# Hybrid transformer block: windowed attention, cross-attention, bidirectional SSD and MLP

A Trainium2 kernel in Tile, and a series of changes to it. Each change is traced through the code, then its result is given.

The kernel records its instructions through `Program` and replays them in `schedule`, with SBUF held as a few large region tiles that `Memory` cuts into rings and PSUM held as eight banks. `stage1` forms keys, values, queries, cross-attention, the convolved SSD inputs and the per-token step sizes, and parks most of them in DRAM tiles. `stage2` walks 16 chunks of 128 tokens; for each chunk and each of two head groups, `ssd_unit` builds a 128 x 1024 weight tile `fr` from decay exponents, which TensorE forms as products of `sr` and `mv`, and applies it to `xs`. `stage3` does the output projection and an MLP whose block products are taken seven at a time. Reads and writes of overlapping bytes in a region or bank are ordered by tracked dependencies.

## The inputs

The reference program's inputs, by name, type and shape:

~~~text
x: float32 [1, 2048, 1024]
mem: float32 [1, 256, 1024]
norm_mix_w: float32 [1, 1024]
w_in: float32 [1, 1024, 3872]
q_norm_w: float32 [1, 64]
k_norm_w: float32 [1, 64]
attn_sink: float32 [1, 8]
conv_w: float32 [1, 5, 1536]
conv_b: float32 [1, 1536]
dt_bias_f: float32 [1, 16]
dt_bias_b: float32 [1, 16]
a_log_f: float32 [1, 16]
a_log_b: float32 [1, 16]
ssd_d: float32 [1, 16]
ssd_norm_w: float32 [1, 1024]
mem_norm_w: float32 [1, 1024]
w_mem_kv: float32 [1, 1024, 1024]
xq_norm_w: float32 [1, 128]
xk_norm_w: float32 [1, 128]
w_out: float32 [1, 2048, 1024]
norm_mlp_w: float32 [1, 1024]
w_mlp_up: float32 [1, 1024, 4096]
w_mlp_down: float32 [1, 4096, 1024]
~~~

## The kernel

This version passes the check below. Parts that the changes do not touch are left out, as marked.

~~~python
import heapq
import numpy as np
import concourse.bass as bass
import concourse.tile as tile
from concourse import mybir
from concourse.masks import make_identity
from concourse._compat import with_exitstack
F32 = mybir.dt.float32
F32R = mybir.dt.float32r
I32 = mybir.dt.int32
AF = mybir.ActivationFunctionType
ALU = mybir.AluOpType
AX = mybir.AxisListType
PSUM = bass.MemoryType.PSUM
DRAM = bass.MemoryType.DRAM
P = 128
D = 1024
T = 2048
NJ = T // P
KT = D // P
HALF = 1024
HJ = HALF // P
BLK = 512
NFF = 32
NCH = 4
ORDER = (1, 5, 6, 3, 7, 2, 4)
EPS = 1e-6
NEG = -1.0e30
NXC = 12
COLS = (("w_mix", 8), ("w_mem", 8), ("w_mlp", 8), ("w_ssd", 8), ("cw", 60), ("cb", 12), ("sd", 8), ("cos", 128), ("sin", 128))
ROWS = (("qw", 64), ("kw", 64), ("xqw", 128), ("xkw", 128), ("sink", 8), ("dtb", 32), ("al", 32))
NCOL, NROW = sum(n for _, n in COLS), sum(n for _, n in ROWS)
XST_W = 1280
CELL = 32
class View:
    def __init__(self, home, ap):
        self.home, self.ap = home, ap
        self.dtype = ap.dtype
    def __getitem__(self, k):
        return View(self.home, self.ap[k])
    def __getattr__(self, name):
        if name not in ("rearrange", "bitcast", "unsqueeze", "broadcast_to"):
            raise AttributeError(name)
        return lambda *a, **k: View(self.home, getattr(self.ap, name)(*a, **k))
    @property
    def shape(self):
        return self.ap.shape
    @property
    def psum(self):
        return isinstance(self.home, int)
# ... lines 51 to 53 left out
class Program:
    RAW = {"DVE": 130, "ACT": 250, "POOL": 105, "PE": 0, "SP": 0}
    LAT = {("PE", "ACT"): 200, ("PE", "DVE"): 200, ("PE", "POOL"): 225, ("ACT", "DVE"): 145, ("ACT", "PE"): 262,
# ... lines 57 to 72 left out
    def shape(self, n, dt):
        if (n, dt) not in self.blanks:
            self.blanks[n, dt] = self.blank.dram_tensor(f"blank{len(self.blanks)}", [P, n], dt, kind="Internal").ap()
        return self.blanks[n, dt]
    def use(self, region, n, dt, use):
        o = Op()
        o.idx, o.eng, o.dur, o.lat, o.bytes = len(self.ops), "", 0.0, 0, 0
        o.succ, o.ready, o.new, o.end, o.vids = [], 0.0, [], -1.0, ()
        key = (region, use)
        def make():
            self.made[key] = self.pool.tile([P, n], dt, tag=region, name=f"{region}_{use}")
        o.fn, o.args, o.kw = make, (), {}
        old = self.touched.get((region, use - 1), ())
        o.ndep = len(old)
        for i in old:
            self.ops[i].succ.append((o, 150))
        self.touched[key] = set()
        self.makers[key] = o.idx
        self.ops.append(o)
        return View(key, self.shape(n, dt))
    def psum(self):
        self.nvid += 1
        return View(self.nvid, self.bank0)
# ... lines 96 to 129 left out
    def free(x):
        n = 1
        for d in (x.ap.ap if isinstance(x, View) else x.ap)[1:]:
            n *= d[1]
        return n
    def cost(self, eng, name, args, kw, aps):
        n = max(self.free(args[0] if args else kw["out"]), 1)
        isap = lambda x: isinstance(x, (View, bass.AP))
# ... lines 138 to 156 left out
        return 475
    def add(self, eng, fn, name, args, kw):
        o = Op()
        o.idx, o.eng, o.fn, o.args, o.kw = len(self.ops), eng, fn, args, kw
# ... lines 161 to 179 left out
        def dep(i, lat):
            if deps.get(i, -1) < lat:
                deps[i] = lat
# ... lines 183 to 311 left out
    def schedule(self):
        self.plan()
        order, bank, ops = self.order, self.bank, self.ops
        tiles = [self.ppool.tile([P, 512], F32, name=f"bank{b}", tag=f"bank{b}") for b in range(self.nbanks)]
        def fix(x):
            if not isinstance(x, View):
                return x
            t = tiles[bank[x.home]] if x.psum else self.made[x.home]
            ap = bass.AP(tensor=t.tensor, offset=x.ap.offset, ap=x.ap.ap)
            return ap if ap.dtype == x.dtype else ap.bitcast(x.dtype)
# ... lines 322 to 326 left out
    def __init__(self, prog, real, eng):
        self._p, self._r, self._e = prog, real, eng
    def __getattr__(self, name):
        fn = getattr(self._r, name)
        return lambda *a, **k: self._p.add(self._e, fn, name, a, k)
class Memory:
    def __init__(self, prog):
        self.prog, self.tags, self.count, self.uses, self.size = prog, {}, {}, {}, {}
    def use(self, region, dt, **tags):
        size = {t: -(-n // CELL) * CELL for t, (n, _) in tags.items()}
        total = sum(size[t] * b for t, (_, b) in tags.items())
        k = self.uses[region] = self.uses.get(region, -1) + 1
        self.size[region] = max(self.size.get(region, 0), total)
        v = self.prog.use(region, total, dt, k)
        at = 0
        for t, (_, b) in tags.items():
            self.tags[t] = (v, at, size[t], b, dt)
            self.count[t] = 0
            at += size[t] * b
    def tile(self, shape, dt, tag):
        v, at, n, k, held = self.tags[tag]
        i = self.count[tag]
        self.count[tag] += 1
        need = int(np.prod(shape[1:]))
        assert need <= n and dt == held, (tag, need, n, dt)
        at += (i % k) * n
        v = v[:shape[0], at:at + need]
        axes = "abcde"[:len(shape) - 1]
        if len(axes) > 1:
            v = v.rearrange("p (%s) -> p %s" % (" ".join(axes), " ".join(axes)), **dict(zip(axes, shape[1:])))
        return v
class Hybrid:
    def __init__(self, ctx, tc, a):
        self.ctx, self.tc, self.a = ctx, tc, a
        sb = ctx.enter_context(tc.tile_pool(name="sb", bufs=1))
        pp = ctx.enter_context(tc.tile_pool(name="pp", bufs=1, space=PSUM))
        self.nc = Program(tc, sb, pp, 8)
        self.mem = Memory(self.nc)
    def load(self, out, in_):
        return self.nc.sync.dma_start(out, in_)
    def store(self, out, in_):
        return self.nc.sync.dma_start(out, in_)
    def split(self, hi, lo, src, scale=None, pool=False):
        nc = self.nc
        if scale is None:
            nc.scalar.copy(hi, src)
            (nc.gpsimd if pool else nc.vector).tensor_tensor(lo, src, hi.bitcast(F32), ALU.subtract)
        else:
            nc.scalar.activation(hi, src, AF.Copy, scale=scale)
            nc.vector.scalar_tensor_tensor(lo, src, scale, hi.bitcast(F32), ALU.mult, ALU.subtract)
    def weights(self, pool, src, shape, pre="w", gp=False):
        nw = int(np.prod(shape))
        raw = pool.tile([P, 1024], F32, "raw" if pre == "w" else pre + "r")
        hi = pool.tile([P, 1024], F32R, pre + "h")
        lo = pool.tile([P, 1024], F32R, pre + "l")
        self.load(raw[:, :nw], src)
        self.split(hi[:, :nw], lo[:, :nw], raw[:, :nw], pool=gp)
        v = lambda t: t[:, :nw].rearrange("p (a b) -> p a b", a=shape[0])
        return v(hi), v(lo)
    def rsqrt(self, pool, v, n):
        nc = self.nc
        y = pool.tile([P, 32], F32, "nr_y")[:, :n]
        h = pool.tile([P, 32], F32, "nr_h")[:, :n]
        t = pool.tile([P, 32], F32, "nr_t")[:, :n]
        nc.vector.tensor_scalar(y.bitcast(I32), v.bitcast(I32), -0.5, 1597463007.0, ALU.mult, ALU.add)
        nc.vector.tensor_scalar(h, v, -0.5, None, ALU.mult)
        for _ in range(3):
            nc.vector.tensor_tensor(t, y, y, ALU.mult)
            nc.vector.tensor_tensor(t, t, h, ALU.mult)
            nc.vector.scalar_tensor_tensor(y, t, 1.5, y, ALU.add, ALU.mult)
        return y
    def ps(self):
        return self.nc.psum()
    def constants(self):
# ... lines 401 to 405 left out
        def c(name, shape):
            return self.mem.tile([P] + shape, F32, "c_" + name)
# ... lines 408 to 426 left out
        def cut(t, table, name, shape=None):
            at = sum(n for k, n in table[:[k for k, _ in table].index(name)])
            v = t[:, at:at + dict(table)[name]]
            return v.rearrange("p (a b) -> p a b", a=shape[0]) if shape else v
# ... lines 431 to 435 left out
        self.qw, self.kw, self.xqw, self.xkw, self.sink, self.dtb, self.al = (
            cut(rows, ROWS, n) for n in ("qw", "kw", "xqw", "xkw", "sink", "dtb", "al"))
        self.r1 = c("r1", [NJ])
        self.dt = c("dt", [NJ, 32])
        self.acs = c("acs", [NJ, 32])
        self.wst = c("wst", [NJ, 32])
        self.dec = c("dec", [NJ, 32])
        self.ssg = c("ssg", [NJ, 2])
        self.edge = c("edge", [NXC, 4])
        self.negA = c("negA", [32])
        yield
        self.load(rows, a["rows"].rearrange("(o n) -> o n", o=1).broadcast_to([P, NROW]))
        nc.vector.tensor_scalar(self.qw, self.qw, 0.125, None, ALU.mult)
        nc.scalar.activation(self.negA, self.al, AF.Exp)
        nc.vector.tensor_scalar(self.negA, self.negA, -1.0, None, ALU.mult)
        yield
    def memory(self):
        m = self.mem
        m.use("small", F32, nr_y=(32, 3), nr_h=(32, 3), nr_t=(32, 3), nr_v=(32, 3), xmx=(32, 2), xsm=(32, 2),
              amx=(32, 3), ang=(32, 3), asm=(32, 3), aes=(32, 3), rm=(32, 1), s2=(32, 2))
    def memory1(self):
        m = self.mem
        for i, (h, l) in enumerate((("X0", "X1"), ("X2", "X3"))):
            m.use(h, F32R, **{f"xh{k}": (1024, 1) for k in range(4 * i, 4 * i + 4)})
            m.use(l, F32R, **{f"xl{k}": (1024, 1) for k in range(4 * i, 4 * i + 4)})
        m.use("W0", F32R, wh=(1024, 4))
        m.use("W1", F32R, wl=(1024, 4))
        m.use("A0", F32R, kmh=(1024, 1), kml=(1024, 1), xqh=(512, 1), xql=(512, 1), kt=(512, 1), ko=(512, 1))
        m.use("A1", F32R, qt=(1024, 1), qs=(1024, 1), mh=(512, 2), ml=(512, 2))
        m.use("B", F32, pre=(1030, 2), cacc=(1026, 2), stg=(1024, 2), tm=(512, 3), bbt=(256, 2))
        m.use("Z", F32, raw=(1024, 2), rrow=(1024, 1), vd=(160, 1), kk=(128, 1), rp_u=(128, 1))
        m.use("C", F32, state=(1024, 2), vm=(1024, 1), rp_w=(128, 1))
    def memory2(self):
        m = self.mem
        m.use("X0", F32R, zxh=(512, 8))
        m.use("X1", F32R, zxl=(512, 8))
        m.use("A0", F32R, zwh=(1024, 2), zwl=(1024, 2))
        m.use("Z", F32, zwr=(1024, 1), zraw=(512, 2), zrow=(512, 1), zt=(512, 2))
        m.use("A1", F32R, mv=(1024, 1), sr=(P, 1), sel=(P, 3), qs=(512, 2), kw=(768, 2))
        m.use("X2", F32, xb=(1536, 2), y=(512, 2))
        m.use("X3", F32, ap=(1536, 2), ysq=(512, 1), ao=(256, 2))
        m.use("W0", F32, fr=(1024, 2), bk=(1024, 2))
        m.use("W1", F32, pb=(1024, 2), ee=(1024, 2))
        m.use("B", F32, xs=(1280, 2), zj=(1024, 2), sf0=(512, 2), sf1=(512, 2), xw=(512, 2), cu=(128, 1))
        m.use("C", F32, apT=(1536, 1), vw=(192, 2), th=(512, 2))
    def memory3(self):
        m = self.mem
        for i, (h, l) in enumerate((("X0", "X1"), ("A0", "A1"), ("X2", "X3"), ("W0", "W1"))):
            m.use(h, F32R, **{f"woh{i}": (1024, 4)})
            m.use(l, F32R, **{f"wol{i}": (1024, 4)})
        m.use("Z", F32, raw=(1024, 3))
        m.use("B", F32, row=(1024, 4), xn=(1024, 3), ar=(512, 2))
        m.use("C", F32, mb=(512, 6))
        m.use("E", F32R, ms=(1024, 3))
        m.use("late", F32R, ah=(512, 4), al=(512, 4))
    def memory4(self):
# ... lines 492 to 494 left out
        m.use("A0", F32, wr0=(1024, 4))
        m.use("A1", F32, wr1=(1024, 4))
        m.use("X2", F32R, wh=(1024, 4))
        m.use("X3", F32R, wl=(1024, 4))
        m.use("W0", F32, u0=(2048, 2))
        m.use("W1", F32, u1=(2048, 2))
        m.use("Z", F32, ws=(1024, 3))
# ... lines 502 to 505 left out
    def scratch(self):
        dp = self.ctx.enter_context(self.tc.tile_pool(name="dram", bufs=1, space=DRAM))
        d = lambda name, shape, dt=F32: dp.tile(shape, dt, name=name, tag=name)
        self.r_d = d("r_d", [T])
        self.xbc_d = d("xbc_d", [NJ, P, NXC, P])
        self.xst_d = d("xst_d", [NJ, P, XST_W])
        self.v_d = d("v_d", [NJ, P, P])
        self.k_d = d("k_d", [P, 4, T])
        self.q_d = d("q_d", [NJ, P, 8 * P])
        self.row_d = d("row_d", [NJ, 2, 2, 8, 2, P])
        self.srow_d = d("srow_d", [NJ, 2, 2, 8, 3, P])
        self.erow_d = d("erow_d", [NJ, 2, 2, 8, P])
        self.pb_d = d("pb_d", [NJ, P, D])
        self.z_d = d("z_d", [NJ, P, 8, P])
        self.mix_d = d("mix_d", [NJ, P, 16, P])
        self.x1_d = d("x1_d", [T, D])
        self.xc_d = d("xc_d", [2, 8, 2, 4, P, BLK])
    def bcast(self, ap, shape):
        return ap.unsqueeze(2).broadcast_to(shape)
    def over(self, ap, n):
        return ap.unsqueeze(1).broadcast_to([P, n, ap.shape[1]])
    def head_norm(self, pool, ps, nh, hd, r, w, out):
        nc = self.nc
        v3 = lambda t: t.rearrange("p (h d) -> p h d", h=nh)
        sq = pool.tile([P, 512], F32, "tm")[:, :nh * hd]
        nc.scalar.activation(sq, ps, AF.Square, scale=r)
        v = pool.tile([P, 16], F32, "nr_v")[:, :nh]
        nc.vector.reduce_sum(v, v3(sq), axis=AX.X)
        nc.vector.tensor_scalar(v, v, 1.0 / hd, EPS, ALU.mult, ALU.add)
        rs = self.rsqrt(pool, v, nh)
        nc.vector.tensor_scalar(rs, rs, r, None, ALU.mult)
        nc.vector.tensor_tensor(v3(out), v3(ps), self.over(w, nh), ALU.mult)
        nc.gpsimd.tensor_tensor(v3(out), v3(out), self.bcast(rs, [P, nh, hd]), ALU.mult)
    def rope(self, pool, t, nh, j):
        nc = self.nc
        tv = t.rearrange("p (h d) -> p h d", h=nh)
        pair = tv[:, :, 0:16].rearrange("p h (b e) -> p h b e", b=2)
        u = pool.tile([P, 8, 2, 8], F32, "rp_u")[:, :nh]
        w = pool.tile([P, 8, 2, 8], F32, "rp_w")[:, :nh]
        full = lambda x: x.unsqueeze(1).unsqueeze(1).broadcast_to([P, nh, 2, 8])
        nc.gpsimd.tensor_tensor(u, pair, full(self.cos[:, j, :]), ALU.mult)
        nc.gpsimd.tensor_tensor(w, pair, full(self.sin[:, j, :]), ALU.mult)
        nc.gpsimd.tensor_tensor(tv[:, :, 0:8], u[:, :, 0, :], w[:, :, 1, :], ALU.subtract)
        nc.gpsimd.tensor_tensor(tv[:, :, 8:16], u[:, :, 1, :], w[:, :, 0, :], ALU.add)
    def mm3(self, out, sh, sl, mh, ml, first, last):
        mm = self.nc.tensor.matmul
        mm(out, sh, mh, start=first, stop=False)
        mm(out, sh, ml, start=False, stop=False)
        mm(out, sl, mh, start=False, stop=last)
    def mem_kv(self, pool):
        nc, a = self.nc, self.a
        rm = self.mem.tile([P, 2], F32, "rm")
        for m in range(2):
            raw = pool.tile([P, 1024], F32, "stg")
# ... lines 560 to 563 left out
        self.kmh = pool.tile([P, 4, 256], F32R, "kmh")
        self.kml = pool.tile([P, 4, 256], F32R, "kml")
        self.vm = pool.tile([P, 2, 512], F32, "vm")
        ps = [[self.ps() for _ in range(2)] for _ in range(2)]
        for g in range(4):
            raw = pool.tile([P, BLK], F32, "stg")
            self.load(raw, a["mem_T"][g // 2][:, (g % 2) * BLK:(g % 2 + 1) * BLK])
            mh = pool.tile([P, BLK], F32R, "mh")
            ml = pool.tile([P, BLK], F32R, "ml")
# ... lines 573 to 582 left out
        for half in range(2):
            for m in range(2):
# ... lines 585 to 587 left out
                km = pool.tile([P, 512], F32, "tm")
# ... lines 589 to 594 left out
    def kv_products(self, pool, t0, tts, w, ps):
# ... lines 596 to 601 left out
        for k in range(KT):
# ... lines 603 to 606 left out
            if len(self.xh) <= k:
                raw = pool.tile([P, 1024], F32, rings[k])
                self.load(raw, a["xT"][k, :, t0:t0 + HALF])
                h = pool.tile([P, 1024], F32R, f"xh{k}")
                l = pool.tile([P, 1024], F32R, f"xl{k}")
# ... lines 612 to 617 left out
    def kv_park(self, pool, ps, tts):
        buf = pool.tile([P, D], F32, "state")
        for i, tt in enumerate(tts):
            v = buf[:, i * 288:(i + 1) * 288]
            self.nc.scalar.copy(v, ps[tt][:, :288])
            ps[tt] = v
    def x_square(self, pool, j):
        ring = "raw" if j < HJ else ("pre", "pre", "stg", "stg", "raw", "raw", "pre", "pre")[j - HJ]
        raw = pool.tile([P, 1024], F32, ring)
        self.load(raw, self.a["x"][j * P:(j + 1) * P, :])
        self.nc.scalar.activation(raw, raw, AF.Square, accum_out=self.r1[:, j:j + 1])
    def x_stats(self, pool, t0):
# ... lines 630 to 634 left out
        self.r_row = pool.tile([P, HALF], F32, "rrow")
        diag = pool.tile([P, HALF], F32, "vm" if t0 else "stg")
# ... lines 637 to 644 left out
    def xbc_col(self, pool, t0, c, w=None):
# ... lines 646 to 648 left out
        pre = pool.tile([P, 1030], F32, "pre")
# ... lines 650 to 670 left out
        acc = pool.tile([P, 1026], F32, "cacc")[:, :n]
# ... lines 672 to 689 left out
        st = pool.tile([P, 1024], F32, "stg")
# ... lines 691 to 699 left out
    def mid_tile(self, pool):
        nc = self.nc
        for b in range(2):
            src = pool.tile([P, 640], F32, "pre")
            self.load(src.rearrange("p (c t) -> p c t", c=5), self.xbc_d[HJ][:, b * 5:b * 5 + 5, :])
            dst = pool.tile([P, 640], F32, "stg")
# ... lines 706 to 710 left out
            self.store(self.xst_d[HJ][:, b * 640:(b + 1) * 640], dst)
    def tm_weights(self, pool, src, ngroups, per, width, w):
        for g in range(ngroups):
            n = min(per, KT - g * per)
            wh, wl = self.weights(pool, src[g][:, :n * width], (n, width), gp=True)
            w += [(wh[:, i, :], wl[:, i, :]) for i in range(n)]
    def tm_product(self, ps, tt, w):
        s = slice(tt * P, (tt + 1) * P)
        for k in range(KT):
            self.mm3(ps, self.xh[k][:, s], self.xl[k][:, s], w[k][0], w[k][1], k == 0, k == KT - 1)
    def kvdt_tile(self, pool, t0, tt, ps):
# ... lines 722 to 724 left out
        vd = pool.tile([P, 160], F32, "vd")
# ... lines 726 to 728 left out
        kk = pool.tile([P, P], F32, "kk")
        self.head_norm(pool, ps[:, 0:P], 2, 64, r, self.kw, kk)
        self.rope(pool, kk, 2, j)
        kt = pool.tile([P, 2, 2, 2, 64], F32R, "kt")
# ... lines 733 to 739 left out
        for i in range(4):
            nc.tensor.transpose(pt[:, i * P:(i + 1) * P], ktv[:, i, :], self.ident)
        ko = pool.tile([P, 4, P], F32R, "ko")
        nc.scalar.copy(ko, pt.rearrange("p (i t) -> p i t", i=4))
        self.store(self.k_d[:, :, j * P:(j + 1) * P], ko.bitcast(F32))
    def dt_half(self, pool, t0):
        nc = self.nc
        j0 = t0 // P
        js = slice(j0, j0 + HJ)
        x = self.dt[:, js, :]
        buf = pool.tile([P, 1024], F32, "stg")
        e, s, q, p = (buf[:, i * 256:(i + 1) * 256].rearrange("p (j h) -> p j h", j=HJ) for i in range(4))
        nc.scalar.activation(e, x, AF.Abs)
        nc.scalar.activation(e, e, AF.Exp, scale=-1.0)
        nc.vector.tensor_scalar(s, e, 2.0, None, ALU.add)
        nc.vector.reciprocal(s, s)
# ... lines 756 to 760 left out
        nc.vector.scalar_tensor_tensor(p, p, 1.0, s, ALU.add, ALU.mult)
        nc.vector.tensor_scalar(e, x, 0.0, None, ALU.max)
        nc.vector.scalar_tensor_tensor(x, p, 2.0, e, ALU.mult, ALU.add)
        nc.vector.tensor_tensor(e, x, self.over(self.negA, HJ), ALU.mult)
        ps = self.ps()
        pv = ps.rearrange("p (x j h) -> p x j h", x=2, j=HJ)
        acs = self.acs[:, js, :]
        for d, tri in ((0, self.triU), (1, self.triL)):
            nc.tensor.matmul(pv[:, 0, :, d * 16:d * 16 + 16], tri, e[:, :, d * 16:d * 16 + 16], start=True, stop=True)
        nc.tensor.matmul(pv[:, 1], self.ones, e, start=True, stop=True)
        nc.vector.tensor_copy(acs, pv[:, 0])
        nc.vector.tensor_tensor(q, pv[:, 1], acs, ALU.subtract)
        nc.scalar.activation(q, q, AF.Exp)
        nc.vector.tensor_tensor(self.wst[:, js, :], q, x, ALU.mult)
        nc.scalar.activation(self.dec[:, js, :], pv[:, 1], AF.Exp)
        nc.vector.tensor_scalar(p, x, 1e-37, None, ALU.max)
        nc.scalar.activation(p, p, AF.Ln)
        nc.vector.tensor_tensor(s, acs, p, ALU.subtract)
        nc.vector.tensor_tensor(e, acs, s, ALU.subtract)
        nc.vector.tensor_tensor(e, e, p, ALU.subtract)
        for b in range(2):
            ab = acs[:, b * 4:b * 4 + 4, :].rearrange("p j (d g c u) -> p j d g c u", d=2, g=2, u=2)
            jj = slice(j0 + b * 4, j0 + b * 4 + 4)
            heads = pool.tile([P, 3, P], F32, "tm")
            by_pair = pool.tile([P, 4, 2, 2, 2, 4], F32, "tm")
            for g in range(2):
                for n, v in enumerate((acs, s, e)):
                    t = heads[:, n, :].rearrange("p (j g d h) -> p j g d h", j=4, g=2, d=2)
                    nc.vector.tensor_copy(t[:, :, g], v[:, b * 4:b * 4 + 4, :].rearrange("p j (d g h) -> p j d g h", d=2, g=2)[:, :, :, g])
                for u in range(2):
                    nc.vector.tensor_copy(by_pair[:, :, g, u], ab[:, :, :, g, :, u])
            pt, pe = self.ps(), self.ps()
            for n in range(3):
                nc.tensor.transpose(pt[:, n * P:(n + 1) * P], heads[:, n, :], self.ident)
            nc.tensor.transpose(pe[:, :P], by_pair.rearrange("p j g u d c -> p (j g u d c)"), self.ident)
            hi, lo = pool.tile([P, 3 * P], F32R, "xqh"), pool.tile([P, 2 * P], F32R, "xql")
            er = pool.tile([P, P], F32, "tm")
            nc.scalar.copy(hi, pt[:, :3 * P])
            nc.vector.tensor_tensor(lo, pt[:, :2 * P], hi[:, :2 * P].bitcast(F32), ALU.subtract)
            nc.scalar.activation(er, pe[:, :P], AF.Exp)
            rows = lambda t, i: t[jj, :, :, :, i, :].rearrange("j g d h t -> (j g d h) t")
            for at, n, t in ((self.row_d, 0, hi[:, :P]), (self.row_d, 1, lo[:, :P]), (self.srow_d, 0, hi[:, P:2 * P]),
                             (self.srow_d, 1, lo[:, P:]), (self.srow_d, 2, hi[:, 2 * P:])):
                self.store(rows(at, n), t.bitcast(F32))
            self.store(self.erow_d[jj].rearrange("j g u x t -> (j g u x) t"), er)
    def q_tile(self, pool, t0, tt, w):
        nc = self.nc
        j = t0 // P + tt
        ps = self.ps()
        self.tm_product(ps, tt, w)
        q = pool.tile([P, 512], F32, "tm")
        self.head_norm(pool, ps, 8, 64, self.r1[:, j:j + 1], self.qw, q)
        self.rope(pool, q, 8, j)
        qt = pool.tile([P, 1024], F32R, "qt")
        qv = qt.rearrange("p (h x d) -> p h x d", h=8, x=2)
        q3 = q.rearrange("p (h d) -> p h d", h=8)
        self.split(qv[:, :, 0, :], qv[:, :, 1, :], q3)
        qs = pool.tile([P, 1024], F32R, "qs")
        for b in range(2):
            pt = self.ps()
            for i in range(4):
                h = b * 4 + i
                nc.tensor.transpose(pt[:, i * P:(i + 1) * P], qt[:, h * P:(h + 1) * P].bitcast(F32), self.ident)
            nc.scalar.copy(qs[:, b * BLK:(b + 1) * BLK], pt)
        self.store(self.q_d[j], qs.bitcast(F32))
    def xattn_tile(self, pool, t0, tt, w):
        nc = self.nc
# ... lines 828 to 831 left out
        q = pool.tile([P, 512], F32, "tm")
        self.head_norm(pool, ps, 4, P, self.r1[:, j:j + 1], self.xqw, q)
        pt = self.ps()
        for h in range(4):
            nc.tensor.transpose(pt[:, h * P:(h + 1) * P], q[:, h * P:(h + 1) * P], self.ident)
        qh = pool.tile([P, 512], F32R, "xqh")
        ql = pool.tile([P, 512], F32R, "xql")
        self.split(qh, ql, pt)
        mx = self.mem.tile([P, 4], F32, "xmx")
        sm = self.mem.tile([P, 4], F32, "xsm")
        pr = pool.tile([P, 1024], F32, "pre")
# ... lines 843 to 858 left out
        pT = pool.tile([P, 1024], F32, "cacc")
# ... lines 860 to 869 left out
        xo = pool.tile([P, 512], F32, "tm")
        nc.scalar.copy(xo, po)
        self.store(self.mix_d[j][:, 4:8, :], xo.rearrange("p (h t) -> p h t", h=4))
    def state_step(self, pool, j, d, xs, bt, tag):
        nc = self.nc
        hs = slice(d * 16, d * 16 + 16)
        xw = pool.tile([P, 1024], F32, tag)
        v3 = lambda t: t.rearrange("p (h d) -> p h d", d=64)
        nc.gpsimd.tensor_tensor(v3(xw), v3(xs), self.bcast(self.wst[:, j, hs], [P, 16, 64]), ALU.mult)
        new = pool.tile([P, D], F32, "state")
# ... lines 880 to 886 left out
    def back_chunk(self, pool, j):
        if j:
            xs = pool.tile([P, 1024], F32, "stg")
            self.load(xs, self.xst_d[j][:, 0:1024])
            bt = pool.tile([P, 256], F32, "bbt")
            self.load(bt, self.xst_d[j][:, 1024:1280])
        if j < NJ - 1:
            self.store(self.pb_d[j], self.sb)
        if j:
            self.state_step(pool, j, 1, xs, bt, "stg")
    def stage1(self):
# ... lines 898 to 902 left out
        self.sb = pool.tile([P, D], F32, "state")
# ... lines 904 to 946 left out
    def z_block(self, pool, b):
        nc, a = self.nc, self.a
        self.zxh, self.zxl = [], []
        for k in range(KT):
            raw = pool.tile([P, BLK], F32, "zraw")
            self.load(raw, a["xT"][k, :, b * BLK:(b + 1) * BLK])
            h = pool.tile([P, BLK], F32R, "zxh")
            l = pool.tile([P, BLK], F32R, "zxl")
# ... lines 955 to 957 left out
        self.z_row = pool.tile([P, BLK], F32, "zrow")
        self.load(self.z_row, self.r_d[b * BLK:(b + 1) * BLK].rearrange("(o n) -> o n", o=1).broadcast_to([P, BLK]))
    def z_first(self, pool):
        self.zxh, self.zxl = [h[:, :BLK] for h in self.xh], [l[:, :BLK] for l in self.xl]
        self.z_row = self.r_row[:, :BLK]
        for c in range(8):
            self.z_col(pool, 0, c, self.z_weights(pool, c, "w"), "tm")
    def z_weights(self, pool, c, pre="zw"):
        return self.weights(pool, self.a["w_z"][c], (KT, P), pre)
    def z_col(self, pool, b, c, w, out="zt"):
# ... lines 968 to 976 left out
        zt = pool.tile([P, BLK], F32, out)
        nc.vector.scalar_tensor_tensor(zt, ps, 0.5, row, ALU.mult, ALU.mult)
        self.store(self.z_d[b * 4:b * 4 + 4, :, c, :].rearrange("j p t -> p j t"), zt.rearrange("p (j t) -> p j t", j=4))
    def att_load(self, pool, j, kv):
        lo, hi = max(j - 1, 0), min(j + 1, NJ - 1)
        n = hi - lo + 1
        qs = pool.tile([P, 4, P], F32R, "qs")
        self.load(qs.bitcast(F32).rearrange("p h t -> p (h t)"), self.q_d[j][:, kv * BLK:(kv + 1) * BLK])
        kk = pool.tile([P, 2, 3 * P], F32R, "kw")
        self.load(kk[:, :, :n * P].bitcast(F32), self.k_d[:, kv * 2:kv * 2 + 2, lo * P:(hi + 1) * P])
        vv = pool.tile([P, 3, 64], F32, "vw")
        self.load(vv[:, :n, :], self.v_d[lo:hi + 1, :, kv * 64:kv * 64 + 64].rearrange("j t c -> t j c"))
        return n, lo - j + 1, qs, kk, vv
    def att_unit(self, pool, j, kv):
# ... lines 991 to 993 left out
        pr = pool.tile([P, 4, 3 * P], F32, "ap")[:, :, :w]
        mx = self.mem.tile([P, 4], F32, "amx")
        ng = self.mem.tile([P, 4], F32, "ang")
        sm = self.mem.tile([P, 4], F32, "asm")
        es = self.mem.tile([P, 4], F32, "aes")
# ... lines 999 to 1009 left out
        for i in range(4):
            nc.scalar.activation(pr[:, i, :], pr[:, i, :], AF.Exp, bias=ng[:, i:i + 1], accum_out=sm[:, i:i + 1])
        nc.vector.tensor_tensor(sm, sm, es, ALU.add)
        nc.vector.reciprocal(sm, sm)
        for i in range(4):
            nc.scalar.activation(pr[:, i, :], pr[:, i, :], AF.Copy, scale=sm[:, i:i + 1])
        pT = pool.tile([P, 3, 512], F32, "apT")
        for blk in range(n):
            pt = self.ps()
            for i in range(4):
                o = (i % 2) * 2 + i // 2
                nc.tensor.transpose(pt[:, o * P:(o + 1) * P], pr[:, i, blk * P:(blk + 1) * P], self.ident)
            nc.scalar.copy(pT[:, blk, :], pt)
        po = self.ps()
        for half in range(2):
# ... lines 1025 to 1027 left out
        ao = pool.tile([P, 256], F32, "ao")
        nc.scalar.copy(ao, po[:, :256])
        self.store(self.mix_d[j][:, kv * 2:kv * 2 + 2, :], ao.rearrange("p (c t) -> p c t", c=2))
    def ssd_load(self, pool, j):
        xb = pool.tile([P, NXC, P], F32, "xb")
        self.load(xb, self.xbc_d[j])
        xs = pool.tile([P, XST_W], F32, "xs")
        self.load(xs, self.xst_d[j])
        pb = pool.tile([P, D], F32, "pb")
        if j < NJ - 1:
            self.load(pb, self.pb_d[j])
        zj = pool.tile([P, 8, P], F32, "zj")
        self.load(zj, self.z_d[j])
        return xb, xs, pb, zj
    def ssd_unit(self, pool, j, g, ld):
        nc = self.nc
        if g == 0:
            ld.append(self.ssd_load(pool, j))
        hf = slice(g * 8, g * 8 + 8)
        t = lambda tag, n=1024: pool.tile([P, n], F32, tag)
        mv, sr = self.mv, self.sr
        for d in range(2):
            o = 64 * g + 32 * d
            self.load(mv[o:o + 2].bitcast(F32).rearrange("p (h t) -> p h t", h=8), self.row_d[j, g, d].rearrange("h l t -> l h t"))
            self.load(sr[o + 2:o + 26].bitcast(F32), self.srow_d[j, g, d].rearrange("h l t -> (h l) t"))
        ee = t("ee")
        for u in range(2):
            self.load(ee[u * 64:u * 64 + 64], self.erow_d[j, g, u].rearrange("(o x) t -> o (x t)", o=1).broadcast_to([64, 1024]))
        ef, eb = ee[:, :BLK], ee[:, BLK:]
        xb, xs, pb, zj = ld[0]
        zg = zj[:, g * 4:g * 4 + 4, :].rearrange("p c t -> p (c t)")
        th = t("th", 512)
        nc.scalar.activation(th, zg, AF.Tanh)
        nc.vector.scalar_tensor_tensor(th, th, 1.0, zg, ALU.add, ALU.mult)
        bT, cT = xb[:, 8 + g, :], xb[:, 10 + g, :]
        pc = self.ps()
        nc.tensor.matmul(pc[:, :P], bT, cT, start=True, stop=True)
        fr, bk = t("fr"), t("bk")
        q4 = lambda x: x.rearrange("p (h l) -> p h l", h=4)
        ident, *masks = self.sel
        for q in range(2):
            s = slice(q * BLK, (q + 1) * BLK)
            for d, to in ((0, fr), (1, bk)):
                pp = self.ps()
                o = 64 * g + 32 * d
                nc.tensor.matmul(pp, sr[o:o + 26], mv[o:o + 26, s], start=True, stop=False)
                nc.tensor.matmul(pp, ident, self.over(masks[d], 4), start=False, stop=True)
                nc.scalar.activation(to[:, s], pp, AF.Exp)
            nc.gpsimd.tensor_tensor(fr[:, s], fr[:, s], bk[:, s], ALU.add)
            nc.vector.tensor_tensor(q4(fr[:, s]), q4(fr[:, s]), self.over(pc[:, :P], 4), ALU.mult)
        xw = t("xw", 512)
        v3 = lambda x: x.rearrange("p (h d) -> p h d", d=64)
        gs = slice(g * BLK, (g + 1) * BLK)
        nc.gpsimd.tensor_tensor(v3(xw), v3(xs[:, gs]), self.bcast(self.wst[:, j, hf], [P, 8, 64]), ALU.mult)
        st = self.sf[g]
        pf = self.ps()
        pq = self.ps()
        for c in range(4):
            o = slice(c * P, (c + 1) * P)
            i = slice(g * BLK + c * P, g * BLK + (c + 1) * P)
            if j:
                nc.tensor.matmul(pf[:, o], st[:, o], cT, start=True, stop=True)
            if j < NJ - 1:
                nc.tensor.matmul(pq[:, o], pb[:, i], cT, start=True, stop=True)
        pd = self.ps()
        for h in range(8):
            u, c = h % 2, h // 2
            nc.tensor.matmul(pd[u * 64:u * 64 + 64, c * P:(c + 1) * P], xs[:, g * BLK + h * 64:g * BLK + h * 64 + 64],
                             fr[:, h * P:(h + 1) * P], start=True, stop=True)
        pn = self.ps()
        if j < NJ - 1:
            nc.tensor.matmul(pn, xs[:, 1024 + g * P:1024 + (g + 1) * P], xw, start=True, stop=True)
        if j:
            nc.vector.tensor_tensor(ef, ef, pf, ALU.mult)
        if j < NJ - 1:
            nc.vector.tensor_tensor(eb, eb, pq, ALU.mult)
            new = pool.tile([P, BLK], F32, f"sf{g}")
            nc.gpsimd.tensor_tensor(v3(new), v3(st), self.bcast(self.dec[:, j, hf], [P, 8, 64]), ALU.mult)
            nc.vector.tensor_tensor(new, new, pn, ALU.add)
            self.sf[g] = new
        if 0 < j < NJ - 1:
            nc.gpsimd.tensor_tensor(ef, ef, eb, ALU.add)
        y = t("y", 512)
        for c in range(4):
            o = slice(c * P, (c + 1) * P)
            nc.vector.scalar_tensor_tensor(y[:, o], xb[:, g * 4 + c, :], self.sd[:, g * 4 + c:g * 4 + c + 1], pd[:, o],
                                           ALU.mult, ALU.add)
        nc.gpsimd.tensor_tensor(y, y, ef if j else eb, ALU.add)
        y3 = y.rearrange("p (c l) -> p c l", c=4)
        nc.vector.tensor_tensor(y, y, th, ALU.mult)
        sq = t("ysq", 512)
        nc.scalar.activation(sq, y, AF.Square)
        nc.gpsimd.tensor_tensor(sq[:, :256], sq[:, :256], sq[:, 256:], ALU.add)
        nc.gpsimd.tensor_tensor(sq[:, :P], sq[:, :P], sq[:, P:256], ALU.add)
        self.store(self.mix_d[j][:, 8 + g * 4:12 + g * 4, :], y3)
        pg = self.ps()
        nc.tensor.matmul(pg[:, 0:1], sq[:, :P], self.ones[:, 0:1], start=True, stop=True)
        nc.vector.tensor_copy(self.ssg[:, j, g:g + 1], pg[:, 0:1])
    def stage2(self):
# ... lines 1127 to 1129 left out
        self.mv, self.sr = pool.tile([P, 1024], F32R, "mv"), pool.tile([P, P], F32R, "sr")
        for t, raw, o in ((self.sr, pool.tile([P, P], F32, "cu"), 1024), (self.mv, pool.tile([P, 1024], F32, "fr"), 0)):
            self.load(raw, self.a["pick"][:, o:o + raw.shape[1]])
            nc.scalar.copy(t, raw)
        self.sel = [pool.tile([P, P], F32R, "sel") for _ in range(3)]
        for t, src in zip(self.sel, (self.ident, self.mask[:, :P], self.mask[:, 2 * P:])):
            nc.scalar.copy(t, src)
        self.sf = []
        for g in range(2):
            st = pool.tile([P, BLK], F32, f"sf{g}")
# ... lines 1140 to 1142 left out
        for b in range(4):
            if b < 3:
                self.z_block(pool, b + 1)
            for jj in range(4):
                j = b * 4 + jj
                ls = []
                for g in range(2):
                    c = jj * 2 + g
                    if b < 3 and (b, c) != (2, 7):
                        zw.append(self.z_weights(pool, (c + 1) % 8))
# ... lines 1153 to 1156 left out
    def out_weights(self, pool, k):
        raw = pool.tile([P, D], F32, "raw")
        hi = pool.tile([P, D], F32R, f"woh{k // 4}")
        lo = pool.tile([P, D], F32R, f"wol{k // 4}")
        self.load(raw, self.a["w_out"][k])
        self.split(hi, lo, raw, self.w_ssd[:, k - 8:k - 7] if k >= 8 else None)
        return hi, lo
    def out_pair(self, pool, tts, w, later):
        nc = self.nc
        mm = nc.tensor.matmul
        acc = []
        for tt in tts:
            t = pool.tile([P, D], F32, "row")
            self.load(t, self.a["x"][tt * P:(tt + 1) * P, :])
            acc.append(t)
        for grp in range(4):
            a = []
            for tt in tts:
                raw = pool.tile([P, BLK], F32, "ar")
                hi = pool.tile([P, BLK], F32R, "ah")
                lo = pool.tile([P, BLK], F32R, "al")
# ... lines 1178 to 1208 left out
    def mid(self, pool, h, i, tts, acc):
        nc = self.nc
        s2 = self.mem.tile([P, 2], F32, "s2")
        xn = []
        for n, tt in enumerate(tts):
            self.store(self.x1_d[tt * P:(tt + 1) * P, :], acc[n])
            t = pool.tile([P, D], F32, "xn")
# ... lines 1216 to 1222 left out
        for kh in range(2):
            for n in range(2):
# ... lines 1225 to 1228 left out
                blk[kh, n] = pool.tile([P, BLK], F32, "mb")
# ... lines 1230 to 1232 left out
        tmp = [pool.tile([P, BLK], F32, "mb")]
        for m in ORDER:
            src = self.right(m, blk, tmp).rearrange("p (a k t) -> p a k t", a=2, k=2)
            st = pool.tile([P, 2, 2, 2, P], F32R, "ms")
# ... lines 1237 to 1291 left out
    def hilo(self, pool, src, tag):
        hi = pool.tile([P, 1024], F32R, tag + "h")
        lo = pool.tile([P, 1024], F32R, tag + "l")
        self.split(hi, lo, src)
        return hi, lo
    def weight_side(self, pool, w, side):
        raw, s = {}, {}
        order = ((0, 0), (1, 0), (1, 1), (0, 1)) if side == self.left else ((0, 0), (0, 1), (1, 1), (1, 0))
        for n, ij in enumerate(order):
            for p in range(2):
                t = pool.tile([P, 1024], F32, "wr0" if n < 2 else "wr1")
                self.load(t, w[ij[0], ij[1], p])
                raw.setdefault(p, {})[ij] = t
        for p in range(2):
            s[p] = [pool.tile([P, 1024], F32, "ws")]
        return lambda m, p: self.hilo(pool, side(m, raw[p], s[p]), "w")
    def mlp_up(self, pool, h, c):
        nc = self.nc
        u = {ij: pool.tile([P, 4, BLK], F32, f"u{n // 2}") for n, ij in enumerate(((0, 0), (1, 1), (0, 1), (1, 0)))}
        make = self.weight_side(pool, self.a["w_up"][c], self.left)
        def left(m, p):
            return [t.rearrange("p (f k m) -> p f k m", f=4, k=2) for t in make(m, p)]
        def right(m, p):
            x = pool.tile([P, 4, 2, 2, P], F32R, f"xr{p}")
            self.load(x.bitcast(F32).rearrange("p i h k t -> p i (h k t)"), self.xc_d[h, m, p].rearrange("i p c -> p i c"))
            return [[x[:, :, l, k, :] for k in range(2)] for l in range(2)]
# ... lines 1318 to 1331 left out
    def mlp_down(self, pool, h, c, u, acc, out):
        nc = self.nc
        make = self.weight_side(pool, self.a["w_down"][c], self.right)
        s = [[pool.tile([P, 1024], F32, "us")] for _ in range(2)]
        a = [{(j, i): u[i, j].rearrange("p f t -> p (f t)")[:, p * 1024:(p + 1) * 1024] for i in range(2) for j in range(2)}
             for p in range(2)]
        def left(m, p):
            return [t.rearrange("p (k t m) -> p t k m", k=2, t=4) for t in self.hilo(pool, self.left(m, a[p], s[p]), "u")]
        def right(m, p):
            return [[t[:, k * BLK:(k + 1) * BLK] for k in range(2)] for t in make(m, p)]
        def evac(m, t, ps):
            i, j = {1: (0, 0), 2: (0, 0), 5: (1, 1), 7: (1, 1), 6: (0, 1), 3: (0, 1), 4: (1, 0)}[m]
            o = acc[i * 4 + t][:, j * BLK:(j + 1) * BLK]
            nc.vector.tensor_tensor(o, o, ps, ALU.add)
            if c == NCH - 1 and m in (2, 3, 7, 4):
                r = h * HALF + (i * 4 + t) * P
                self.store(out[r:r + P, j * BLK:(j + 1) * BLK], o)
        self.seven(left, right, evac)
    def stage3(self, out):
# ... lines 1351 to 1365 left out
        for h in range(2):
            acc = []
            for tt in range(HJ):
                t = pool.tile([P, D], F32, "acc")
# ... lines 1370 to 1375 left out
def hybrid_kernel(ctx, tc, a, out):
    k = Hybrid(ctx, tc, a)
    k.scratch()
    k.memory()
    k.stage1()
    k.stage2()
    k.stage3(out)
    k.nc.schedule()
def kernel(**inputs):
# ... lines 1385 to 1388 left out
    for name, v in layouts(inputs).items():
        arrays[f"in_{name}_dram"] = v
        a[name] = nc.dram_tensor(f"in_{name}_dram", v.shape, mybir.dt.from_np(v.dtype), kind="ExternalInput").ap()
    out = nc.dram_tensor("out_0_dram", (T, D), F32, kind="ExternalOutput").ap()
# ... lines 1393 to 1396 left out
def layouts(inp):
# ... lines 1398 to 1404 left out
    o["mem_T"] = c(mem.T.reshape(2, 4, P, 256).transpose(0, 2, 1, 3)).reshape(2, P, 1024)
    rows = [f[n][0] for n in ("q_norm_w", "k_norm_w", "xq_norm_w", "xk_norm_w", "attn_sink", "dt_bias_f", "dt_bias_b",
                              "a_log_f", "a_log_b")]
    o["rows"] = np.concatenate(rows)
    w = f["w_in"][0]
    cols = np.cumsum([0, 512, 128, 128, 1024, 1536, 32, 512])
    sec = [w[:, cols[i]:cols[i + 1]] for i in range(7)]
    def stationary(m):
        n = m.shape[1] // P
        return c(m.reshape(KT, P, n, P).transpose(2, 1, 0, 3)).reshape(n, P, KT * P)
    def moving(m, per):
        k, n = m.shape[0] // P, m.shape[1]
        g = -(-k // per)
        z = np.zeros((g * per, P, n), m.dtype)
        z[:k] = m.reshape(k, P, n)
        return c(z.reshape(g, per, P, n).transpose(0, 2, 1, 3)).reshape(g, P, per * n)
# ... lines 1421 to 1432 left out
    o["w_down"] = c(down.transpose(0, 1, 5, 2, 4, 3, 6)).reshape(NCH, 2, 2, 2, P, 1024)
    pick = np.zeros((4, 32, 1024 + P), np.float32)
    pick[:, :2, 1024:] = 1.0
    for h in range(8):
        pick[:, 2 + 3 * h:5 + 3 * h, h * P:(h + 1) * P] = -1.0
    o["pick"] = pick.reshape(P, 1024 + P)
    inv = np.power(np.float32(500000.0), -np.arange(0, 16, 2, dtype=np.float32) / np.float32(16))
    ang = (np.arange(T, dtype=np.float32)[:, None] * inv[None, :].astype(np.float32)).astype(np.float32)
    tab = lambda t: c(t.astype(np.float32).reshape(NJ, P, 8).transpose(1, 0, 2))
    cols = [f[n][0].reshape(8, P).T for n in ("norm_mix_w", "mem_norm_w", "norm_mlp_w", "ssd_norm_w")]
    cols += [f["conv_w"][0].T.reshape(NXC, P, 5).transpose(1, 0, 2), f["conv_b"][0].reshape(NXC, P).T,
# ... lines 1444 to 1447 left out
~~~

## The check

Each version is built for the chip and then run in the instruction-level simulator with its race detector on. The run must end, and the outputs must be finite and agree with the reference within bounds. A version can fail by a data race (a PSUM bank conflict among them), a semaphore race, a deadlock, NaN or inf, wrong values, a read of memory that it has not written, or a refusal by the build. The simulator fills memory that was never written with NaN and refuses most reads of bytes that still belong to an earlier tile. Tile gives a tile its slot at its first write; tiles of one tag take their slots in the order in which the code first writes them, while other ready work may be reordered; a deadlock over slots is found when the kernel is built.

## Change 1, to the kernel above

~~~diff
--- before.py
+++ after.py
@@ -512,8 +512,7 @@
         self.v_d = d("v_d", [NJ, P, P])
         self.k_d = d("k_d", [P, 4, T])
         self.q_d = d("q_d", [NJ, P, 8 * P])
-        self.row_d = d("row_d", [NJ, 2, 2, 8, 2, P])
-        self.srow_d = d("srow_d", [NJ, 2, 2, 8, 3, P])
+        self.row_d = d("row_d", [2, NJ, 2, 2, 8, 2, P])
         self.erow_d = d("erow_d", [NJ, 2, 2, 8, P])
         self.pb_d = d("pb_d", [NJ, P, D])
         self.z_d = d("z_d", [NJ, P, 8, P])
@@ -776,32 +775,28 @@
         nc.vector.tensor_scalar(p, x, 1e-37, None, ALU.max)
         nc.scalar.activation(p, p, AF.Ln)
         nc.vector.tensor_tensor(s, acs, p, ALU.subtract)
-        nc.vector.tensor_tensor(e, acs, s, ALU.subtract)
-        nc.vector.tensor_tensor(e, e, p, ALU.subtract)
         for b in range(2):
             ab = acs[:, b * 4:b * 4 + 4, :].rearrange("p j (d g c u) -> p j d g c u", d=2, g=2, u=2)
             jj = slice(j0 + b * 4, j0 + b * 4 + 4)
-            heads = pool.tile([P, 3, P], F32, "tm")
+            heads = [pool.tile([P, 4, 2, 2, 8], F32, "tm") for _ in range(2)]
             by_pair = pool.tile([P, 4, 2, 2, 2, 4], F32, "tm")
             for g in range(2):
-                for n, v in enumerate((acs, s, e)):
-                    t = heads[:, n, :].rearrange("p (j g d h) -> p j g d h", j=4, g=2, d=2)
+                for v, t in zip((acs, s), heads):
                     nc.vector.tensor_copy(t[:, :, g], v[:, b * 4:b * 4 + 4, :].rearrange("p j (d g h) -> p j d g h", d=2, g=2)[:, :, :, g])
                 for u in range(2):
                     nc.vector.tensor_copy(by_pair[:, :, g, u], ab[:, :, :, g, :, u])
             pt, pe = self.ps(), self.ps()
-            for n in range(3):
-                nc.tensor.transpose(pt[:, n * P:(n + 1) * P], heads[:, n, :], self.ident)
+            for n, t in enumerate(heads):
+                nc.tensor.transpose(pt[:, n * P:(n + 1) * P], t.rearrange("p j g d h -> p (j g d h)"), self.ident)
             nc.tensor.transpose(pe[:, :P], by_pair.rearrange("p j g u d c -> p (j g u d c)"), self.ident)
-            hi, lo = pool.tile([P, 3 * P], F32R, "xqh"), pool.tile([P, 2 * P], F32R, "xql")
+            hi, lo = pool.tile([P, 2 * P], F32R, "xqh"), pool.tile([P, 2 * P], F32R, "xql")
             er = pool.tile([P, P], F32, "tm")
-            nc.scalar.copy(hi, pt[:, :3 * P])
-            nc.vector.tensor_tensor(lo, pt[:, :2 * P], hi[:, :2 * P].bitcast(F32), ALU.subtract)
+            self.split(hi, lo, pt[:, :2 * P])
             nc.scalar.activation(er, pe[:, :P], AF.Exp)
-            rows = lambda t, i: t[jj, :, :, :, i, :].rearrange("j g d h t -> (j g d h) t")
-            for at, n, t in ((self.row_d, 0, hi[:, :P]), (self.row_d, 1, lo[:, :P]), (self.srow_d, 0, hi[:, P:2 * P]),
-                             (self.srow_d, 1, lo[:, P:]), (self.srow_d, 2, hi[:, 2 * P:])):
-                self.store(rows(at, n), t.bitcast(F32))
+            for i, t in enumerate((hi, lo)):
+                for n in range(2):
+                    self.store(self.row_d[n, jj, :, :, :, i, :].rearrange("j g d h t -> (j g d h) t"),
+                               t[:, n * P:(n + 1) * P].bitcast(F32))
             self.store(self.erow_d[jj].rearrange("j g u x t -> (j g u x) t"), er)
     def q_tile(self, pool, t0, tt, w):
         nc = self.nc
@@ -1048,8 +1043,8 @@
         mv, sr = self.mv, self.sr
         for d in range(2):
             o = 64 * g + 32 * d
-            self.load(mv[o:o + 2].bitcast(F32).rearrange("p (h t) -> p h t", h=8), self.row_d[j, g, d].rearrange("h l t -> l h t"))
-            self.load(sr[o + 2:o + 26].bitcast(F32), self.srow_d[j, g, d].rearrange("h l t -> (h l) t"))
+            self.load(mv[o:o + 2].bitcast(F32).rearrange("p (h t) -> p h t", h=8), self.row_d[0, j, g, d].rearrange("h l t -> l h t"))
+            self.load(sr[o + 2:o + 18].bitcast(F32), self.row_d[1, j, g, d].rearrange("h l t -> (h l) t"))
         ee = t("ee")
         for u in range(2):
             self.load(ee[u * 64:u * 64 + 64], self.erow_d[j, g, u].rearrange("(o x) t -> o (x t)", o=1).broadcast_to([64, 1024]))
@@ -1070,7 +1065,7 @@
             for d, to in ((0, fr), (1, bk)):
                 pp = self.ps()
                 o = 64 * g + 32 * d
-                nc.tensor.matmul(pp, sr[o:o + 26], mv[o:o + 26, s], start=True, stop=False)
+                nc.tensor.matmul(pp, sr[o:o + 18], mv[o:o + 18, s], start=True, stop=False)
                 nc.tensor.matmul(pp, ident, self.over(masks[d], 4), start=False, stop=True)
                 nc.scalar.activation(to[:, s], pp, AF.Exp)
             nc.gpsimd.tensor_tensor(fr[:, s], fr[:, s], bk[:, s], ALU.add)
@@ -1434,7 +1429,7 @@
     pick = np.zeros((4, 32, 1024 + P), np.float32)
     pick[:, :2, 1024:] = 1.0
     for h in range(8):
-        pick[:, 2 + 3 * h:5 + 3 * h, h * P:(h + 1) * P] = -1.0
+        pick[:, 2 + 2 * h:4 + 2 * h, h * P:(h + 1) * P] = -1.0
     o["pick"] = pick.reshape(P, 1024 + P)
     inv = np.power(np.float32(500000.0), -np.arange(0, 16, 2, dtype=np.float32) / np.float32(16))
     ang = (np.arange(T, dtype=np.float32)[:, None] * inv[None, :].astype(np.float32)).astype(np.float32)
~~~

The third row per head is removed: `row_d` now carries `acs` and `s` as hi/lo pairs, `srow_d` goes, and the contraction shrinks from 26 partitions to 18. Two things are to be checked: whether the hi and lo rows of `s` alone keep the exponent accurate enough, and whether the "tm" ring of three slots serves the four tiles taken per `b`.

`nc.vector.tensor_tensor(s, acs, p, ALU.subtract)` rounds once, by at most half a unit in the last place: 2^-16 for |s| between 256 and 512. `acs` is itself an fp32 sum copied from PSUM, rounded at the same scale. `self.split` gives a `hi` and a `lo` row for each. The rows of `s` go to index 1 of `row_d`, 16 of them land on `sr[o + 2:o + 18]`, and `pick` puts -1.0 on rows `2 + 2 * h` and `3 + 2 * h`, the last being row 17. The exponent therefore remains `acs(t) - s` to fp32 rounding, and Exp turns that small absolute error into an equally small relative one.

With `tm=(512, 3)`, two `heads` tiles and `by_pair` fill three slots and `er` returns to the first. Slots are only columns of one region tile, by `at += (i % k) * n`, so nothing waits for a free slot. The transpose reading `heads[0]` is recorded before the activation writing `er`, and the overlap orders them. In the next `b`, `by_pair` takes `er`'s columns after the `erow_d` store's read.

Verdict: it passes the check.

Result: the version passed the check.

## Change 2, on top of change 1

This one passes the check and is taken as given; a later change starts from it.

~~~diff
--- before.py
+++ after.py
@@ -1054,6 +1054,16 @@
         th = t("th", 512)
         nc.scalar.activation(th, zg, AF.Tanh)
         nc.vector.scalar_tensor_tensor(th, th, 1.0, zg, ALU.add, ALU.mult)
+        fr = t("fr")
+        for q in range(2):
+            s = slice(q * BLK, (q + 1) * BLK)
+            pp = [self.ps(), self.ps()]
+            for d in range(2):
+                o = 64 * g + 32 * d
+                nc.tensor.matmul(pp[d], sr[o:o + 18], mv[o:o + 18, s], start=True, stop=True)
+            nc.scalar.copy(fr[:, s], pp[1])
+            nc.vector.tensor_tensor(fr[:, s], pp[0], fr[:, s], ALU.min)
+            nc.scalar.activation(fr[:, s], fr[:, s], AF.Exp)
         bT, cT = xb[:, 8 + g, :], xb[:, 10 + g, :]
         pc = self.ps()
         nc.tensor.matmul(pc[:, :P], bT, cT, start=True, stop=True)
~~~

## Change 3, to the kernel above

~~~diff
--- before.py
+++ after.py
@@ -1070,7 +1070,7 @@
             for d, to in ((0, fr), (1, bk)):
                 pp = self.ps()
                 o = 64 * g + 32 * d
-                nc.tensor.matmul(pp, sr[o:o + 26], mv[o:o + 26, s], start=True, stop=False)
+                nc.tensor.matmul(pp, sr[o:o + 18], mv[o:o + 18, s], start=True, stop=False)
                 nc.tensor.matmul(pp, ident, self.over(masks[d], 4), start=False, stop=True)
                 nc.scalar.activation(to[:, s], pp, AF.Exp)
             nc.gpsimd.tensor_tensor(fr[:, s], fr[:, s], bk[:, s], ALU.add)
@@ -1434,7 +1434,7 @@
     pick = np.zeros((4, 32, 1024 + P), np.float32)
     pick[:, :2, 1024:] = 1.0
     for h in range(8):
-        pick[:, 2 + 3 * h:5 + 3 * h, h * P:(h + 1) * P] = -1.0
+        pick[:, 2 + 2 * h:4 + 2 * h, h * P:(h + 1) * P] = -1.0
     o["pick"] = pick.reshape(P, 1024 + P)
     inv = np.power(np.float32(500000.0), -np.arange(0, 16, 2, dtype=np.float32) / np.float32(16))
     ang = (np.arange(T, dtype=np.float32)[:, None] * inv[None, :].astype(np.float32)).astype(np.float32)
~~~

The decay matmul in `ssd_unit` now contracts 18 partitions instead of 26, and `pick` places -1.0 on two rows per head instead of three. Two things are to be checked: whether rows `2 + 2h` and `3 + 2h` of `sr`, as loaded from `srow_d`, belong to head `h`, and whether the 18 partitions hold every row that the eight heads need.

`srow_d` is still `[NJ, 2, 2, 8, 3, P]`, and its load still fills `sr[o + 2:o + 26]` in the order `(h l) t` with three rows per head. Row `2 + k` therefore belongs to head `k // 3`. The new `pick` weights k = 2h and 2h + 1 for head h. Head 0 gets its own hi and lo rows, but head 2 gets head 1's lo row and remainder, and head 3 gets head 2's hi and lo.

The 18 partitions stop at k = 15. The rows of heads 6 and 7 are k = 18 to 23, so they are never contracted; head 6 is given head 4's rows and head 7 is given head 4's remainder and head 5's hi row.

For head 3 the product is `acs` of head 3 at t minus `s` of head 2. Each head has its own `al`, so these sums no longer cancel at t = s', and the argument is not held below ln dt. Where the other head has decayed by more than about 88.7 further, `nc.scalar.activation(to[:, s], pp, AF.Exp)` passes fp32's range and writes inf on the unmasked triangle.

Verdict: it produces NaN or inf.

Result: the version produced NaN or inf.

~~~text
NonfiniteError: dt.float32@bank4_81_set:[[512, 128], [1, 512]]_acted has 2507 nonfinite elements, 3.82537841796875%
~~~

## Change 4, on top of change 1

~~~diff
--- before.py
+++ after.py
@@ -772,9 +772,6 @@
         nc.scalar.activation(q, q, AF.Exp)
         nc.vector.tensor_tensor(self.wst[:, js, :], q, x, ALU.mult)
         nc.scalar.activation(self.dec[:, js, :], pv[:, 1], AF.Exp)
-        nc.vector.tensor_scalar(p, x, 1e-37, None, ALU.max)
-        nc.scalar.activation(p, p, AF.Ln)
-        nc.vector.tensor_tensor(s, acs, p, ALU.subtract)
         for b in range(2):
             ab = acs[:, b * 4:b * 4 + 4, :].rearrange("p j (d g c u) -> p j d g c u", d=2, g=2, u=2)
             jj = slice(j0 + b * 4, j0 + b * 4 + 4)
~~~

The clamp of `x`, its logarithm in `p` and the subtraction that writes `s` are removed from `dt_half`; the copies into `heads` stay. Two things are to be checked: whether `s` holds `acs` minus the logarithm of dt when it is copied into `heads`, and whether the exponent formed from `sr` and `mv` in `ssd_unit` still brings in the factor dt.

`nc.vector.scalar_tensor_tensor(p, p, 1.0, s, ALU.add, ALU.mult)` reads `s` as a factor of the softplus series, before the matmuls with `triU` and `triL` have produced `acs`. Every line from there to the copies into `heads` is printed, and with the subtraction gone none of them writes `s`. What `zip((acs, s), heads)` copies is therefore an operand of the series, formed from `e`. It contains neither `acs` nor the logarithm of dt, both of which are formed later or not at all. The bytes have been written, so the read itself is legal.

In `ssd_unit` the 16 rows on `sr[o + 2:o + 18]` now carry that operand. The product is `acs(t)` minus a term that does not follow the running sum, where `acs(t) - acs(s') + ln dt(s')` is meant. Exp then gives the decay from the chunk's edge to t, times a factor from that operand, for every source token s', without the factor dt.

The masks still choose the triangle and `pc` is still multiplied in, but each weight of `fr` lacks exp(-acs(s')) * dt(s'). The `pd` matmuls sum `xs` with these weights, and `y` goes through `mix_d` into the output projection with wrong values.

Verdict: it gives wrong values.

Result: the version gave wrong values.

~~~text
output 0 (1, 2048, 1024): relative error 7.993e-01 (under 2e-2 is asked for); farthest at (0, 1840, 519): -42.83095169067383 for 25.706573486328125
~~~

## Change 5, on top of change 2

~~~diff
--- before.py
+++ after.py
@@ -471,12 +471,12 @@
         m.use("X1", F32R, zxl=(512, 8))
         m.use("A0", F32R, zwh=(1024, 2), zwl=(1024, 2))
         m.use("Z", F32, zwr=(1024, 1), zraw=(512, 2), zrow=(512, 1), zt=(512, 2))
-        m.use("A1", F32R, mv=(1024, 1), sr=(P, 1), sel=(P, 3), qs=(512, 2), kw=(768, 2))
+        m.use("A1", F32R, mv=(1024, 1), sr=(P, 1), qs=(512, 2), kw=(768, 2))
         m.use("X2", F32, xb=(1536, 2), y=(512, 2))
         m.use("X3", F32, ap=(1536, 2), ysq=(512, 1), ao=(256, 2))
-        m.use("W0", F32, fr=(1024, 2), bk=(1024, 2))
+        m.use("W0", F32, fr=(1024, 2), wt=(1024, 2))
         m.use("W1", F32, pb=(1024, 2), ee=(1024, 2))
-        m.use("B", F32, xs=(1280, 2), zj=(1024, 2), sf0=(512, 2), sf1=(512, 2), xw=(512, 2), cu=(128, 1))
+        m.use("B", F32, xs=(1280, 2), zj=(1024, 2), sf0=(512, 2), sf1=(512, 2), xw=(512, 2), cu=(128, 2), cl=(128, 2))
         m.use("C", F32, apT=(1536, 1), vw=(192, 2), th=(512, 2))
     def memory3(self):
         m = self.mem
@@ -512,7 +512,7 @@
         self.v_d = d("v_d", [NJ, P, P])
         self.k_d = d("k_d", [P, 4, T])
         self.q_d = d("q_d", [NJ, P, 8 * P])
-        self.row_d = d("row_d", [2, NJ, 2, 2, 8, 2, P])
+        self.row_d = d("row_d", [NJ, 2, 2, 8, 2, P])
         self.erow_d = d("erow_d", [NJ, 2, 2, 8, P])
         self.pb_d = d("pb_d", [NJ, P, D])
         self.z_d = d("z_d", [NJ, P, 8, P])
@@ -772,31 +772,24 @@
         nc.scalar.activation(q, q, AF.Exp)
         nc.vector.tensor_tensor(self.wst[:, js, :], q, x, ALU.mult)
         nc.scalar.activation(self.dec[:, js, :], pv[:, 1], AF.Exp)
-        nc.vector.tensor_scalar(p, x, 1e-37, None, ALU.max)
-        nc.scalar.activation(p, p, AF.Ln)
-        nc.vector.tensor_tensor(s, acs, p, ALU.subtract)
         for b in range(2):
             ab = acs[:, b * 4:b * 4 + 4, :].rearrange("p j (d g c u) -> p j d g c u", d=2, g=2, u=2)
             jj = slice(j0 + b * 4, j0 + b * 4 + 4)
-            heads = [pool.tile([P, 4, 2, 2, 8], F32, "tm") for _ in range(2)]
+            by_head = pool.tile([P, 4, 2, 2, 8], F32, "tm")
             by_pair = pool.tile([P, 4, 2, 2, 2, 4], F32, "tm")
             for g in range(2):
-                for v, t in zip((acs, s), heads):
-                    nc.vector.tensor_copy(t[:, :, g], v[:, b * 4:b * 4 + 4, :].rearrange("p j (d g h) -> p j d g h", d=2, g=2)[:, :, :, g])
+                nc.vector.tensor_copy(by_head[:, :, g], acs[:, b * 4:b * 4 + 4, :].rearrange("p j (d g h) -> p j d g h", d=2, g=2)[:, :, :, g])
                 for u in range(2):
                     nc.vector.tensor_copy(by_pair[:, :, g, u], ab[:, :, :, g, :, u])
             pt, pe = self.ps(), self.ps()
-            for n, t in enumerate(heads):
-                nc.tensor.transpose(pt[:, n * P:(n + 1) * P], t.rearrange("p j g d h -> p (j g d h)"), self.ident)
+            nc.tensor.transpose(pt[:, :P], by_head.rearrange("p j g d h -> p (j g d h)"), self.ident)
             nc.tensor.transpose(pe[:, :P], by_pair.rearrange("p j g u d c -> p (j g u d c)"), self.ident)
-            hi, lo = pool.tile([P, 2 * P], F32R, "xqh"), pool.tile([P, 2 * P], F32R, "xql")
+            hi, lo = pool.tile([P, P], F32R, "xqh"), pool.tile([P, P], F32R, "xql")
             er = pool.tile([P, P], F32, "tm")
-            self.split(hi, lo, pt[:, :2 * P])
+            self.split(hi, lo, pt[:, :P])
             nc.scalar.activation(er, pe[:, :P], AF.Exp)
             for i, t in enumerate((hi, lo)):
-                for n in range(2):
-                    self.store(self.row_d[n, jj, :, :, :, i, :].rearrange("j g d h t -> (j g d h) t"),
-                               t[:, n * P:(n + 1) * P].bitcast(F32))
+                self.store(self.row_d[jj, :, :, :, i, :].rearrange("j g d h t -> (j g d h) t"), t.bitcast(F32))
             self.store(self.erow_d[jj].rearrange("j g u x t -> (j g u x) t"), er)
     def q_tile(self, pool, t0, tt, w):
         nc = self.nc
@@ -1038,13 +1031,14 @@
         nc = self.nc
         if g == 0:
             ld.append(self.ssd_load(pool, j))
-        hf = slice(g * 8, g * 8 + 8)
+        hf, hb = slice(g * 8, g * 8 + 8), slice(16 + g * 8, 16 + g * 8 + 8)
         t = lambda tag, n=1024: pool.tile([P, n], F32, tag)
+        h3 = lambda x: x.rearrange("p (h l) -> p h l", h=8)
         mv, sr = self.mv, self.sr
         for d in range(2):
             o = 64 * g + 32 * d
-            self.load(mv[o:o + 2].bitcast(F32).rearrange("p (h t) -> p h t", h=8), self.row_d[0, j, g, d].rearrange("h l t -> l h t"))
-            self.load(sr[o + 2:o + 18].bitcast(F32), self.row_d[1, j, g, d].rearrange("h l t -> (h l) t"))
+            self.load(mv[o:o + 2].bitcast(F32).rearrange("p (h t) -> p h t", h=8), self.row_d[j, g, d].rearrange("h l t -> l h t"))
+            self.load(sr[o + 2:o + 18].bitcast(F32), self.row_d[j, g, d].rearrange("h l t -> (h l) t"))
         ee = t("ee")
         for u in range(2):
             self.load(ee[u * 64:u * 64 + 64], self.erow_d[j, g, u].rearrange("(o x) t -> o (x t)", o=1).broadcast_to([64, 1024]))
@@ -1067,19 +1061,11 @@
         bT, cT = xb[:, 8 + g, :], xb[:, 10 + g, :]
         pc = self.ps()
         nc.tensor.matmul(pc[:, :P], bT, cT, start=True, stop=True)
-        fr, bk = t("fr"), t("bk")
-        q4 = lambda x: x.rearrange("p (h l) -> p h l", h=4)
-        ident, *masks = self.sel
-        for q in range(2):
-            s = slice(q * BLK, (q + 1) * BLK)
-            for d, to in ((0, fr), (1, bk)):
-                pp = self.ps()
-                o = 64 * g + 32 * d
-                nc.tensor.matmul(pp, sr[o:o + 18], mv[o:o + 18, s], start=True, stop=False)
-                nc.tensor.matmul(pp, ident, self.over(masks[d], 4), start=False, stop=True)
-                nc.scalar.activation(to[:, s], pp, AF.Exp)
-            nc.gpsimd.tensor_tensor(fr[:, s], fr[:, s], bk[:, s], ALU.add)
-            nc.vector.tensor_tensor(q4(fr[:, s]), q4(fr[:, s]), self.over(pc[:, :P], 4), ALU.mult)
+        cu, cl = t("cu", P), t("cl", P)
+        nc.vector.tensor_tensor(cu, pc[:, :P], self.triU, ALU.mult)
+        nc.vector.tensor_tensor(cl, pc[:, :P], self.triL, ALU.mult)
+        wt = t("wt")
+        nc.gpsimd.tensor_tensor(h3(wt), self.over(cl, 8), self.bcast(self.dt[:, j, hb], [P, 8, P]), ALU.mult)
         xw = t("xw", 512)
         v3 = lambda x: x.rearrange("p (h d) -> p h d", d=64)
         gs = slice(g * BLK, (g + 1) * BLK)
@@ -1136,9 +1122,6 @@
         for t, raw, o in ((self.sr, pool.tile([P, P], F32, "cu"), 1024), (self.mv, pool.tile([P, 1024], F32, "fr"), 0)):
             self.load(raw, self.a["pick"][:, o:o + raw.shape[1]])
             nc.scalar.copy(t, raw)
-        self.sel = [pool.tile([P, P], F32R, "sel") for _ in range(3)]
-        for t, src in zip(self.sel, (self.ident, self.mask[:, :P], self.mask[:, 2 * P:])):
-            nc.scalar.copy(t, src)
         self.sf = []
         for g in range(2):
             st = pool.tile([P, BLK], F32, f"sf{g}")
~~~

`row_d` now carries only `acs` for both operands, the masked `fr`/`bk` loop and `sel` are removed, and `cu`, `cl` and `wt` are formed from `pc`, the triangles and `self.dt`. Two things are to be checked: whether `fr`, as the `pd` matmuls read it, includes `pc` and both directions' dt, and whether `ALU.min` selects the right direction's exponent on each triangle.

`fr` is written in one place now: the loop that copies `pp[1]`, takes the `ALU.min` with `pp[0]` and applies Exp. After that come `cu`, `cl` and `wt`. `wt` receives `cl` times the backward dt from `self.dt[:, j, hb]`; no later line of `ssd_unit`, which is printed in full, reads `wt`, and none reads `cu`. The `pd` matmuls still take `fr[:, h * P:(h + 1) * P]`. That tile holds a decay alone: it has no factor `pc`, and dt of neither direction, since `row_d` carries only `acs`.

The minimum is right. `negA` is negative, so for t after s' the forward `acs(t) - acs(s')` is at most 0 and the backward one at least 0; before s' the signs swap, and on the diagonal both are 0. Each triangle gets its own direction's exponent, and Exp stays at or below 1.

The break is thus the missing weight. `pd` sums `xs` over all 128 tokens of the chunk with weights exp(decay), where the weight should also carry the product of `bT` and `cT` and the step dt. `y` adds this to the state terms, so finite but wrong values reach `mix_d` and the output.

Verdict: it gives wrong values.

Result: the version gave wrong values.

~~~text
output 0 (1, 2048, 1024): relative error 6.964e-01 (under 2e-2 is asked for); farthest at (0, 295, 998): -18.48546600341797 for 44.934852600097656
~~~
